# A change to a kernel

A Trainium2 kernel in Tile. Each change is traced through the code before it is run; then its result is given, and at the end why.

## The inputs

From the reference program:

~~~python
D_MODEL = 2048
BATCH = 1
SEQ = 256
DEPTH = 1
CTX_LEN = 256
GRID_W = 64
ATTN_HEADS = 8
ATTN_HEAD_DIM = 64
ATTN_VALUE_DIM = 2 * ATTN_HEAD_DIM
ATTN_WIDTH = ATTN_HEADS * ATTN_VALUE_DIM
QK_WIDTH = 2 * ATTN_HEADS * ATTN_HEAD_DIM
ROPE_THETA = 10000.0
Q_BLOCK = 128
POOL_WINDOWS = (2, 4, 8, 16)
POOL_GROUPS = len(POOL_WINDOWS)
POOL_WIDTH = D_MODEL // 2
POOL_GROUP_DIM = POOL_WIDTH // POOL_GROUPS
N_BRANCHES = 2
D_FF = 4 * D_MODEL
EPS = 1e-6
Q_OFF = 0
K_OFF = Q_OFF + QK_WIDTH
V_OFF = K_OFF + QK_WIDTH
P_OFF = V_OFF + ATTN_WIDTH
G_OFF = P_OFF + POOL_WIDTH
IN_WIDTH = G_OFF + N_BRANCHES * D_MODEL
kernel_name = "hybrid_diffattn_pool_dit_layer"
_drawn_inputs = setup_inputs
def setup_inputs(seed: int = 0) -> dict:
    key = jax.random.key(seed)
    ks = jax.random.split(key, 24)
    f32 = jnp.float32
    def nrm(k, shape, scale):
        return jax.random.normal(k, shape, f32) * scale
    return {
        "x": nrm(ks[0], (BATCH, SEQ, D_MODEL), 1.0),
        "c": nrm(ks[1], (BATCH, D_MODEL), 1.0),
        "ctx": nrm(ks[2], (BATCH, CTX_LEN, D_MODEL), 1.0),
        "c_ctx": nrm(ks[3], (D_MODEL,), 1.0),
        "w_mod": nrm(ks[4], (DEPTH, D_MODEL, 6 * D_MODEL), D_MODEL ** -0.5),
        "b_mod": nrm(ks[5], (DEPTH, 6 * D_MODEL), 0.02),
        "norm_attn_w": 1.0 + nrm(ks[6], (DEPTH, D_MODEL), 0.1),
        "w_in": nrm(ks[7], (DEPTH, D_MODEL, IN_WIDTH), D_MODEL ** -0.5),
        "q_norm_w": 1.0 + nrm(ks[8], (DEPTH, ATTN_HEAD_DIM), 0.1),
        "k_norm_w": 1.0 + nrm(ks[9], (DEPTH, ATTN_HEAD_DIM), 0.1),
        "lambda_q1": nrm(ks[10], (DEPTH, ATTN_HEAD_DIM), 0.1),
        "lambda_k1": nrm(ks[11], (DEPTH, ATTN_HEAD_DIM), 0.1),
        "lambda_q2": nrm(ks[12], (DEPTH, ATTN_HEAD_DIM), 0.1),
        "lambda_k2": nrm(ks[13], (DEPTH, ATTN_HEAD_DIM), 0.1),
        "subln_w": 1.0 + nrm(ks[14], (DEPTH, ATTN_VALUE_DIM), 0.1),
        "pool_w": nrm(ks[15], (DEPTH, POOL_GROUPS, POOL_GROUP_DIM, POOL_GROUP_DIM), POOL_GROUP_DIM ** -0.5),
        "pool_scale": 1.0 + nrm(ks[16], (DEPTH, POOL_WIDTH), 0.1),
        "w_a_up": nrm(ks[17], (DEPTH, ATTN_WIDTH, D_MODEL), ATTN_WIDTH ** -0.5),
        "w_b_up": nrm(ks[18], (DEPTH, POOL_WIDTH, D_MODEL), POOL_WIDTH ** -0.5),
        "w_o": nrm(ks[19], (DEPTH, D_MODEL, D_MODEL), D_MODEL ** -0.5),
        "norm_mlp_w": 1.0 + nrm(ks[20], (DEPTH, D_MODEL), 0.1),
        "w_ff1": nrm(ks[21], (DEPTH, D_MODEL, D_FF), D_MODEL ** -0.5),
        "w_ff2": nrm(ks[22], (DEPTH, D_FF, D_MODEL), D_FF ** -0.5),
    }
def setup_inputs(seed=0):
    import zlib
    import numpy as np
    out = dict(_drawn_inputs(seed))
    spreads = {}
    factors = {'q_norm_w': 4.508,
     'k_norm_w': 3.719,
     'lambda_q1': 200.0,
     'lambda_q2': 158.096,
     'lambda_k2': 8.0}
    for name, (base, spread) in spreads.items():
        noise = np.random.default_rng([zlib.crc32(name.encode()), seed]).standard_normal(out[name].shape)
        drawn = base * np.exp(spread * noise) if base else spread * noise
        out[name] = __import__('jax').numpy.asarray(drawn.astype(out[name].dtype))
    for name, factor in factors.items():
        out[name] = (out[name] * factor).astype(out[name].dtype)
    return out
~~~

## The kernel

This version passes the check below. Parts that the changes do not touch are left out, as marked.

~~~python
import math
from functools import partial
from contextlib import ExitStack
import numpy as np
import concourse.bass as bass
import concourse.tile as tile
from concourse import mybir
from concourse._compat import with_exitstack
F32 = mybir.dt.float32
F32R = mybir.dt.float32r
AF = mybir.ActivationFunctionType
ALU = mybir.AluOpType
AX = mybir.AxisListType
P = 128
D = 2048
KT = D // P
T = 256
NH = 8
EPS = 1e-6
LAM0 = 0.8 - 0.6 * math.exp(0.0)
SQ_MAX = 3.39e38
SUM_MAX = 3.385e38
EVERY = 4.4
WINDOWS = (2, 4, 8, 16)
PRM = {}
_o = 0
for _n, _w in (("ident", 128), ("c", 16), ("cc", 16), ("bca", 16), ("bsa", 16), ("nw", 16),
               ("pscale", 8), ("subln", 1), ("edge", 60), ("stack", 32)):
    PRM[_n] = (_o, _o + _w)
    _o += _w
PRM_W = _o
PRQ = {}
_o = 0
for _n, _w in (("cos", 128), ("sin", 128), ("wq", 64), ("wk", 64), ("lq1", 64), ("lk1", 64),
               ("lq2", 64), ("lk2", 64)):
    PRQ[_n] = (_o, _o + _w)
    _o += _w
PRQ_W = _o
@with_exitstack
def layer(ctx: ExitStack, tc, a, out):
    nc = tc.nc
    pool = ctx.enter_context(tc.tile_pool(name="sb", bufs=1))
    psum = ctx.enter_context(tc.tile_pool(name="ps", bufs=8, space=bass.MemoryType.PSUM))
    rows = ctx.enter_context(tc.tile_pool(name="rows", bufs=2, space=bass.MemoryType.DRAM))
    pe, gp = nc.tensor, nc.gpsimd
    pin = tc.keep_in_program_order
    ordered = [False]
    ordered_pe = [False]
    class Engine:
        def __init__(self, engine, flag):
            self.engine = engine
            self.flag = flag
        def __getattr__(self, name):
            emit = getattr(self.engine, name)
            return (lambda *a, **k: pin(emit(*a, **k))) if self.flag[0] else emit
    act, vec, pe, sp = Engine(nc.scalar, ordered), Engine(nc.vector, ordered), Engine(nc.tensor, ordered_pe), nc.sync
    def bank(name):
        return psum.tile([P, 512], F32, tag="ps", name=name)
    def work(name, shape=None, dt=F32):
        return pool.tile(shape or [P, 512], dt, tag="w2", name=name, bufs=9)
    def s16(name, shape, dt=F32):
        return pool.tile(shape, dt, tag="s16", name=name, bufs=7)
    def s8(name, shape, dt=F32):
        return pool.tile(shape, dt, tag="s8", name=name, bufs=2)
    def small(name, n):
        return pool.tile([P, 16], F32, tag="sm", name=name, bufs=12)[:, 0:n]
    def pairtile(name):
        return s16(name, [P, 2, 8, T], F32R)
    mods = {}
    late = [None]
    credit = [0.0]
    credit_rate = [0.0]
    waiting = []
    def later(n, fn):
        waiting.append([n, fn])
    def tick():
        for w in waiting:
            w[0] -= 1
        while waiting:
            due = [w for w in waiting if w[0] <= 0]
            if not due:
                break
            waiting.remove(due[0])
            due[0][1]()
    def flush():
        while waiting:
            waiting.pop(0)[1]()
    def raw_chunk(src, n=1024):
        raw = pool.tile([P, n], F32, tag="raw", name="raw", bufs=5)
        sp.dma_start(raw, src)
        return raw
    def chain(*gens):
        for g in gens:
            yield from g
    stream = []
    def plan(name, *idx, rate=0.0):
        stream.append(((name,) + idx, rate))
    for f in range(KT):
        for i in range(4):
            plan("w_m", f, i)
            if (f, i) == (9, 0):
                plan("prq")
        if f == 0:
            for i in range(4):
                plan("cT", i)
        if f % 2 == 0:
            plan("w_k", 0, f // 2)
            plan("w_q", 0, f // 2)
    FIRST_LOADS = len(stream)
    for n, g, rate in (("w_v", 0, 0.75), ("w_q", 1, 1.0), ("w_k", 1, 1.5), ("w_v", 1, 1.5)):
        for ch in range(8):
            plan(n, g, ch, rate=0.0 if (n, g) == ("w_v", 1) and ch < 3 else rate)
    for g in range(4):
        for i in range(4):
            plan("w_p", 2 * g + i // 2, i % 2, rate=0.5)
            if g > 1 and i == 1:
                plan("pool_w", g - 2)
    for g in range(4):
        for n, nk in (("w_gb_in", 8), ("w_b", 4), ("w_ga_in", 8), ("w_a", 4)):
            for ch in range(nk):
                plan(n, g, ch, rate=0.6)
                if g == 0 and n == "w_gb_in" and ch in (1, 7):
                    plan("pool_w", 2 if ch == 1 else 3)
    for g in range(4):
        for ch in range(8):
            plan("w_o", g, ch, rate=0.5 if g < 2 else 0.0)
            if ch % 4 == 0:
                plan("x", ch // 4, g)
    for b in range(9):
        if b == 0:
            for k in range(KT):
                plan("w_ff1a", k, rate=0.25 if k > 3 else 0.0)
        elif b < 8:
            for i in range(16):
                plan("w_ff1", 8 * b - 8 + i // 2, i % 2, rate=0.25)
        for g in range(4 if b > 0 else 0):
            for ch in range(4):
                plan("w_ff2", b - 1, g, ch, rate=0.25)
    AHEAD = 2
    FIRST_AHEAD = 6
    x1s = []
    first = []
    early = []
    def x1_tile():
        if not x1s:
            x1s.append(s16("x1", [P, 2, D]))
        return x1s[0]
    loaded = []
    done = [0]
    wide = [None]
    def mod_raw(f, i):
        home = f % 2 if f > 7 else f % 4
        if home == 0:
            return pool.tile([P, 1024], F32, tag="raw", name="raw", bufs=5)
        n = 2 if home == 1 else 4
        if i % n == 0:
            wide[0] = (s8 if home == 1 else s16)("raw", [P, n, 1024])
        return wide[0][:, i % n, :]
    def load_next():
        key, rate = stream[len(loaded)]
        src = a[key[0]]
        for i in key[1:]:
            src = src[i]
        if key[0] == "prq":
            nc.sync.dma_start(prq, src)
            loaded.append((key, None, None))
            return
        if key[0] in ("cT", "x"):
            dst = cT[:, 4 * key[1]:4 * key[1] + 4, :] if key[0] == "cT" else x1_tile()[:, key[1], key[2] * 512:key[2] * 512 + 512]
            nc.sync.dma_start(dst, src)
            loaded.append((key, None, None))
            return
        n = src.shape[-1]
        if key[0] == "w_m":
            raw = mod_raw(*key[1:])
            sp.dma_start(raw, src)
            loaded.append((key, raw, raw))
            return
        if key[0] in ("w_k", "w_q") and key[1] == 0:
            raw = pool.tile([P, n], F32, tag="aT", name="raw", bufs=2)
            sp.dma_start(raw, src)
            loaded.append((key, raw, raw))
            return
        raw = raw_chunk(src, n)
        if key == ("w_ff1a", 0):
            hi, lo = (pool.tile([P, n], F32R, tag="aT", name=nm, bufs=2) for nm in ("hi0", "lo0"))
        elif key == ("w_o", 3, 4):
            pair = s8("pair", [P, 2, 1024], F32R)
            hi, lo = pair[:, 0, :], pair[:, 1, :]
        elif key in (("w_ff1a", 2), ("w_ff1a", 3)):
            i = 2 * (key[1] - 2)
            if i == 0:
                early.append(s16("early", [P, 4, 1024], F32R))
            hi, lo = early[0][:, i, :], early[0][:, i + 1, :]
        elif key == ("w_ff1a", 1):
            halves = [[work(nm, dt=F32R) for nm in ("hi1", "lo1")] for _ in range(2)]
            for h in range(2):
                split(*halves[h], raw[:, h * 512:h * 512 + 512])
            loaded.append((key, *zip(*halves)))
            return
        else:
            hi = pool.tile([P, n], F32R, tag="whi", name="whi", bufs=3)
            lo = pool.tile([P, n], F32R, tag="wlo", name="wlo", bufs=3)
        act.copy(hi, raw)
        vec.tensor_sub(lo, raw, hi.bitcast(F32))
        loaded.append((key, hi, lo))
        credit[0] += rate if late[0] is not None else 0.0
        credit_rate[0] = rate
        while credit[0] >= 1.0:
            credit[0] -= 1.0
            if "gm" not in mods or mods["gm"] is not None or key[0] in ("w_ff1a", "w_ff1"):
                next(late[0], None)
    def wchunk(*key, ahead=AHEAD):
        while len(loaded) < min(done[0] + 1 + ahead, len(stream)) or loaded[done[0]][1] is None:
            if loaded and done[0] < len(loaded) and loaded[done[0]][1] is None:
                done[0] += 1
                continue
            load_next()
        got, hi, lo = loaded[done[0]]
        assert got == key, (got, key)
        loaded[done[0]] = None
        done[0] += 1
        tick()
        return hi, lo
    def first_chunk(*key):
        return wchunk(*key, ahead=min(FIRST_AHEAD, FIRST_LOADS - done[0] - 1))[0]
    def split(hi, lo, src):
        act.copy(hi, src)
        vec.tensor_sub(lo, src, hi.bitcast(F32))
    def mm3(o, l_hi, l_lo, r_hi, r_lo, start, stop):
        pe.matmul(o, l_hi, r_hi, start=start, stop=False)
        pe.matmul(o, l_hi, r_lo, start=False, stop=False)
        pe.matmul(o, l_lo, r_hi, start=False, stop=stop)
    def rsq(v, n, div, tag=None):
        mk = (lambda nm: small(nm, n)) if n <= 16 else (lambda nm: work(nm, [P, n]))
        y = mk(tag or "rq_y")
        pin(act.activation(y, v, AF.Ln, scale=div * 2.0 ** -64, bias=epsb))
        act.activation(y, y, AF.Exp, scale=-0.5, bias=ebias)
        t = mk("rq_t")
        vec.scalar_tensor_tensor(t, y, -0.5 * div, y, ALU.mult, ALU.mult)
        vec.scalar_tensor_tensor(t, v, EPS / div, t, ALU.add, ALU.mult)
        vec.scalar_tensor_tensor(y, t, 1.5, y, ALU.add, ALU.mult)
        return y
    prm = pool.tile([P, PRM_W], F32, tag="prm", name="prm")
    prq = pool.tile([P, PRQ_W], F32, tag="macc", name="prq", bufs=1)
    nc.sync.dma_start(prm, a["prm"])
    xT = s16("xT", [P, KT, T])
    cT = s16("cT", [P, KT, T])
    for i in range(4):
        nc.sync.dma_start(xT[:, 4 * i:4 * i + 4, :], a["xT"][i])
    def pr(name):
        lo, hi = PRM[name]
        return prm[:, lo:hi]
    def pq(name):
        lo, hi = PRQ[name]
        return prq[:, lo:hi]
    ident = pr("ident")
    ebias = pool.tile([P, 1], F32, tag="ebias", name="ebias")
    vec.memset(ebias, -32.0 * math.log(2.0))
    epsb = pool.tile([P, 1], F32, tag="epsb", name="epsb")
    vec.memset(epsb, EPS * 2.0 ** -64)
    mean = pool.tile([P, P], F32, tag="mean", name="mean")
    vec.memset(mean, 1.0 / P)
    sg = work("sg", [P, 32])
    act.activation(sg, prm[:, PRM["c"][0]:PRM["cc"][1]], AF.Sigmoid)
    tc.keep_in_program_order(act.preload_act_table_set("natural_log_exp_and_others"))
    sil = pool.tile([P, 2, KT], F32, tag="sil", name="sil")
    vec.tensor_mul(sil.rearrange("p a k -> p (a k)"), sg, prm[:, PRM["c"][0]:PRM["cc"][1]])
    cv = work("cv", [P, KT, 32])
    vec.memset(cv, 0.0)
    vec.tensor_copy(cv[:, :, 0:2], sil.rearrange("p a k -> p k a"))
    stack = pr("stack")
    vec.tensor_scalar(pr("bca"), pr("bca"), 1.0, None, ALU.add)
    bias2 = prm[:, PRM["bca"][0]:PRM["bsa"][1]].rearrange("p (a k) -> p a k", a=2)
    tabs = pool.tile([P, 4, 2, 64], F32, tag="tabs", name="tabs")
    wkt = pool.tile([P, 64], F32, tag="wkt", name="wkt")
    nlam = pool.tile([P, 1], F32, tag="nlam", name="nlam")
    sub8 = pool.tile([P, 1], F32, tag="sub8", name="sub8")
    vec.tensor_scalar(sub8, pr("subln"), 1.0 - LAM0, None, ALU.mult)
    def tables(part):
        if part == 0:
            vec.tensor_copy(wkt, pq("wk"))
            vec.tensor_scalar(pq("wq"), pq("wq"), 0.125, None, ALU.mult)
        if part < 2:
            wv = pq(("wq", "wk")[part])
            for t in range(2):
                vec.tensor_mul(tabs[:, 2 * part, t, :], pq("cos")[:, t * 64:t * 64 + 64], wv)
                so = tabs[:, 2 * part + 1, t, :].rearrange("p (a b f) -> p a b f", a=2, b=2)
                si = pq("sin")[:, t * 64:t * 64 + 64].rearrange("p (a b f) -> p a b f", a=2, b=2)
                wr = wv.rearrange("p (a b f) -> p a b f", a=2, b=2)
                for b in range(2):
                    vec.tensor_mul(so[:, :, b, :], si[:, :, b, :], wr[:, :, 1 - b, :])
            return
        lm = work("lm", [P, 2, 64])
        lam2 = small("lam2", 2)
        for i in range(2):
            vec.tensor_mul(lm[:, i, :], pq(f"lq{i + 1}"), pq(f"lk{i + 1}"))
        vec.reduce_sum(lam2, lm, axis=AX.X)
        act.activation(lam2, lam2, AF.Exp)
        vec.tensor_sub(nlam, lam2[:, 1:2], lam2[:, 0:1])
        vec.tensor_scalar(nlam, nlam, -LAM0, None, ALU.add)
    hL = [pairtile("hL0")]
    hC = [pairtile("hC0")]
    def act_slice(tiles, k, part):
        return tiles[k // 8][:, part, k % 8, :]
    def both(tiles, k):
        return tiles[k // 8][:, :, k % 8, :]
    def tok(tiles, k, part, t):
        return tiles[k // 8][:, part, k % 8, t * P:t * P + P]
    def mod_tile(f, ps):
        raws = [first_chunk("w_m", f, i) for i in range(4)]
        c = (f % 2) * T
        for i in range(4):
            for j in range(4):
                k = 4 * i + j
                pe.matmul(ps[32 * j:32 * j + 32, c:c + T], cv[:, k, :], raws[i][:, j * T:j * T + T],
                          start=k < 4, stop=k >= 12)
        blocks = work("blocks", [P, T])
        vec.transpose(blocks, ps[:, c:c + T])
        return blocks.rearrange("p (a g r) -> p a g r", a=2, g=4)
    def mod_columns(f, blocks):
        pt = bank("modT")
        for g in range(4):
            pe.matmul(pt[32 * g:32 * g + 32, 0:4], stack, blocks[:, :, g, 0:2], start=True, stop=True)
        c3 = small("col", 4).rearrange("p (a c) -> p a c", a=2)
        vec.tensor_add(c3, pt[:, 0:4].rearrange("p (a c) -> p a c", a=2), bias2[:, :, f:f + 1].broadcast_to([P, 2, 2]))
        vec.tensor_scalar(c3[:, 0, :], c3[:, 0, :], pr("nw")[:, f:f + 1], None, ALU.mult)
        return c3
    def hidden(f, c3):
        us = []
        for t, src in enumerate((xT, cT)[:len(rms)]):
            u = work("hw", [P, T])
            vec.scalar_tensor_tensor(u, src[:, f, :], c3[:, 0, t:t + 1], rms[t], ALU.mult, ALU.mult)
            us.append(u)
        for t, u in enumerate(us):
            add_shift(f, t, u, c3)
    def hidden_context(f, c3):
        u = work("hw", [P, T])
        vec.scalar_tensor_tensor(u, cT[:, f, :], c3[:, 0, 1:2], rms[1], ALU.mult, ALU.mult)
        add_shift(f, 1, u, c3)
    def add_shift(f, t, u, c3):
        ht, k8 = (hL, hC)[t][f // 8], f % 8
        bias = c3[:, 1, t:t + 1]
        act.activation(ht[:, 0, k8, :], u, AF.Identity, bias=bias)
        vec.scalar_tensor_tensor(ht[:, 1, k8, :], u, bias, ht[:, 0, k8, :].bitcast(F32), ALU.add, ALU.subtract)
    def tokens(nt):
        return [(hL, 0), (hL, 1), (hC, 0), (hC, 1)][:nt]
    def xmm(banks, toks, k, hi, lo, sl, first, last):
        for ps, (h, t) in zip(banks, toks):
            mm3(ps, tok(h, k, 0, t), tok(h, k, 1, t), hi[:, sl], lo[:, sl], first, last)
    def xstat(w, banks, toks, nk=8, last=1, more=0, held_back=None):
        for ch in range(nk - last + 1):
# ... lines 353 to 355 left out
            if ch == nk - last:
                order.sort(key=lambda o: o[2])
            groups = [order] if n == 1 else [[o for o in order if o[2] == t] for t in range(len(banks))]
            for group in groups:
                for part in range(2):
                    for i, kk, t in group:
                        k = 2 * (ch + i) + kk
                        h, tt = toks[t]
                        wt = chunks[i][part][:, kk * 512:kk * 512 + 512]
                        if part == 0:
                            pe.matmul(banks[t], tok(h, k, 0, tt), wt, start=k == 0, stop=False)
                            pe.matmul(banks[t], tok(h, k, 1, tt), wt, start=False, stop=False)
                        elif held_back is not None and group is groups[-1] and k >= 2 * nk - 3:
                            held_back.append(partial(pe.matmul, banks[t], tok(h, k, 0, tt), wt, start=False,
                                                     stop=k == 2 * nk - 1))
# ... lines 371 to 374 left out
    def qk_evac(ps, tt, g, dest, tab, wait):
        raw = work("qraw")
        act.copy(raw, ps)
        sq = work("qsq")
        act.activation(sq, ps, AF.Square)
        ss = small("qss", 8)
        vec.reduce_sum(ss, sq.rearrange("p (h d) -> p h d", d=64), axis=AX.X)
        r = rsq(ss, 8, 1.0 / 64)
        r3 = raw.rearrange("p (h d) -> p h d", d=64)
        vec.tensor_mul(r3, r3, r.unsqueeze(2).broadcast_to([P, 8, 64]))
        if tt < 2:
            sq3 = sq.rearrange("p (h d) -> p h d", d=64)
            for ax in range(2):
                for b in range(2):
                    o = ax * 32 + b * 16
                    i = ax * 32 + (1 - b) * 16
                    vec.tensor_mul(sq3[:, :, o:o + 16], r3[:, :, i:i + 16],
                                   tabs[:, tab + 1, tt, o:o + 16].unsqueeze(1).broadcast_to([P, 8, 16]))
            vec.tensor_mul(r3, r3, tabs[:, tab, tt, :].unsqueeze(1).broadcast_to([P, 8, 64]))
            gp.tensor_add(raw, raw, sq)
        else:
            vec.tensor_mul(r3, r3, wkt.unsqueeze(1).broadcast_to([P, 8, 64]))
        def turn():
            pt = bank("qkT")
            for i in range(4):
                pin(pe.transpose(pt[:, i * P:i * P + P], raw[:, i * P:i * P + P], ident))
            act.copy(dest[:, 4 * g:4 * g + 4, tt * P:tt * P + P], pt.rearrange("p (i t) -> p i t", t=P))
            turned[g] += 1
        later(wait, turn)
    def squares(src, i):
        sq = [work("sq") for _ in range(2)]
        for h in range(2):
            k = 4 * i + 2 * h
            act.activation(sq[h], src[:, k:k + 2, :].rearrange("p a t -> p (a t)"), AF.Square)
        return sq
    def square_sums(sq, sb, i):
        vec.tensor_add(sq[0], sq[0], sq[1])
        for h in range(2):
            pe.matmul(sb[:, 0:T], mean, sq[0][:, h * T:h * T + T], start=(i + h == 0), stop=(i + h == 4))
    fb = {}
    held = {}
    def product(n, k):
        w = "w_q" if n == "q" else "w_k"
        if w not in fb:
            fb[w] = [bank(f"{w}_{t}") for t in range(4 if n != "q" else 2)]
        hi, lo = held[w, k // 2]
        kk = k % 2
        for t in range(2):
            t4 = t + (2 if n == "kc" else 0)
            xmm([fb[w][t4]], [tokens(4)[t4]], k, hi, lo, slice(kk * 512, kk * 512 + 512), k == 0, k == KT - 1)
    cols = {}
    ordered_pe[0] = ordered[0] = True
    sb = bank("ssq")
# ... lines 428 to 431 left out
    def features(f):
        if f == 8:
            hL.append(pairtile("hL1"))
            hC.append(pairtile("hC1"))
        cols[f] = mod_columns(f, blocks[f])
        hidden(f, cols[f])
    def keep(w, j, raw):
        if w == "w_k":
            if not first:
                first.append(s16("first", [P, 4, 1024], F32R))
            i = 2 * (j % 2)
            held[w, j] = first[0][:, i, :], first[0][:, i + 1, :]
        else:
            held[w, j] = [pool.tile([P, 1024], F32R, tag=tag, name=tag, bufs=3) for tag in ("whi", "wlo")]
        split(*held[w, j], raw)
    for f in range(KT):
        if f % 2 == 0:
# ... lines 449 to 466 left out
        if f == 0:
            rms.append(rsq(sb[:, 0:T], T, P / D, "rms"))
            hidden_context(0, cols[0])
            product("kx", 0)
            product("q", 0)
# ... lines 472 to 486 left out
    def late_gen():
        for name in ("ga", "cm", "sm", "gm"):
            if name == "ga":
                dst = ga_bc
            elif name == "gm":
                mods["gm"] = None
                yield
                mods["gm"] = s8("gm_bc", [P, D])
                dst = mods["gm"]
            else:
                if "sb" not in mods:
                    mods["sb"] = s16("sb", [P, 2, D])
                dst = mods["sb"][:, 0 if name == "cm" else 1, :]
            for half in range(2):
                yield
                o = dst[:, half * 1024:half * 1024 + 1024]
                gp.memset(o, 0.0)
                nc.gpsimd.dma_start(o[0:1, :], a["b_" + name][half])
                norm_w = None
                for k in range(KT):
                    raw = raw_chunk(a["w_" + name][half, k])
                    if name == "cm" and k == 8:
                        norm_w = pool.tile([P, 1024], F32, tag="macc", name="nmw", bufs=1)[0:1, :]
                        nc.gpsimd.dma_start(norm_w, a["nmw"][half])
                    later(2 if credit_rate[0] < 1 else 1, partial(late_part, o, raw, k))
                    if k == KT - 1:
                        later(2 if credit_rate[0] < 1 else 1, partial(late_fold, o, norm_w, P // 2))
                    yield
    def late_part(o, raw, k):
        pin(vec.scalar_tensor_tensor(o, raw, sil[:, 0, k:k + 1], o, ALU.mult, ALU.add))
    def late_fold(o, norm_w, n):
        if n > 0:
            nc.gpsimd.dma_start(o[0:n, :], o[n:2 * n, :], accum_op=ALU.add)
            later(1, partial(late_fold, o, norm_w, n // 2))
            return
        if norm_w is not None:
            gp.tensor_scalar(o[0:1, :], o[0:1, :], 1.0, None, ALU.add)
            gp.tensor_mul(o[0:1, :], o[0:1, :], norm_w)
        row = rows.tile([1, 1024], F32, tag="row", name="row")
        nc.gpsimd.dma_start(row, o[0:1, :])
        later(1, lambda: nc.gpsimd.dma_start(o, row.broadcast_to([P, 1024])))
    late[0] = late_gen()
    v = s16("v", [P, 4, 1024])
    values = [0]
    def v_group(g):
        bs = [bank(f"v{g}_{t}") for t in range(4)]
        for ch, w in enumerate(xstat(("w_v", g), bs, tokens(4))):
            yield w if g == 0 or ch > 1 else 2 * ch
        for t in range(4):
            act.copy(v[:, t, g * 512:g * 512 + 512], bs[t])
        values[0] += 4
    def k_group(g):
        bs = [bank(f"k{g}_{t}") for t in range(4)]
        for ch, w in enumerate(xstat(("w_k", g), bs, tokens(4))):
            if ch < 7:
                yield w
        for t in range(4):
            qk_evac(bs[t], t, g, kT, 2, 3 + t)
        yield w
    def q_group(g):
        bs = [bank(f"q{g}_{t}") for t in range(2)]
        for _ in xstat(("w_q", g), bs, tokens(2)):
            yield 0
        for t in range(2):
            qk_evac(bs[t], t, g, qT, 0, 4 + t)
# ... lines 552 to 555 left out
    def scores(h, qt):
        pp, mx, sm = [], small("mx", 2), small("sm2", 2)
        bs = []
        for p in range(2):
            ps = bank("sc")
            sl = slice(64 * p, 64 * p + 64)
            pe.matmul(ps, qT[sl, h, qt * P:qt * P + P], kT[sl, h, :], start=True, stop=True)
            vec.reduce_max(mx[:, p:p + 1], ps, axis=AX.X, negate=True)
            bs.append(ps)
        for p in range(2):
            e = work("e")
            act.activation(e, bs[p], AF.Exp, bias=mx[:, p:p + 1], accum_out=sm[:, p:p + 1])
            pp.append(e)
        r = small("rs", 2)
        vec.reciprocal(r, sm)
        vec.tensor_mul(r[:, 1:2], r[:, 1:2], nlam)
        act.activation(pp[1], pp[1], AF.Copy, scale=r[:, 1:2])
        vec.scalar_tensor_tensor(pp[0], pp[0], r[:, 0:1], pp[1], ALU.mult, ALU.add)
        return pp[0]
    def a_transpose(h, qt, at):
        if qt == 0:
            aTs[h] = pool.tile([P, 4, T], F32, tag="aT", name="aT", bufs=2)
        pt = bank("aTp")
        for i in range(4):
            pin(pe.transpose(pt[:, i * P:i * P + P], at[:, i * P:i * P + P], ident))
        act.copy(aTs[h][:, :, qt * P:qt * P + P], pt.rearrange("p (i t) -> p i t", t=P))
    def av(h):
# ... lines 583 to 589 left out
        if h % 2 == 1:
            osb = work("osb")
            act.copy(osb, ps)
            sq = work("osq")
            act.activation(sq, ps, AF.Square)
            gp.tensor_scalar(sq, sq, SQ_MAX, None, ALU.min)
            def norm():
                sp = bank("osum")
                pin(pe.matmul(sp, mean, sq, start=True, stop=True))
                r = rsq(sp, 512, 1.0)
                vec.scalar_tensor_tensor(r, sp, SUM_MAX / P, r, ALU.is_lt, ALU.mult)
                vec.scalar_tensor_tensor(osb, osb, sub8, r, ALU.mult, ALU.mult)
                o2 = osb.rearrange("p (a t) -> p a t", t=T)
                split(oT[:, 0, h - 1:h + 1, :], oT[:, 1, h - 1:h + 1, :], o2)
                heads[0] += 2
            later(5, norm)
    def attention(h0, h1):
        units = [(h, qt) for h in range(h0, h1) for qt in range(2)]
        behind = []
        for u in units + [None, None]:
            while u and turned[u[0] // 4] < 6 or len(behind) == 2 and behind[0][1] == 1 and values[0] < behind[0][0]:
                yield
            if u:
                behind.append((*u, scores(*u)))
            if len(behind) > 2 or not u:
                h, qt, at = behind.pop(0)
                a_transpose(h, qt, at)
                if qt == 1 and h > h0:
                    av(h - 1)
            yield
# ... lines 620 to 654 left out
    def pool_diff(g, w, ps, sums):
        d = work("d")
        n0, n1 = w // 2, w // 2 - 1
        e0 = PRM["edge"][0] + sum(x - 1 for x in WINDOWS[:g]) * 2
        for i, s in enumerate(sums):
            pin(vec.tensor_mul(s[:, 0:n0], s[:, 0:n0], prm[:, e0:e0 + n0]))
            if n1:
                vec.tensor_mul(s[:, T - n1:T], s[:, T - n1:T], prm[:, e0 + n0:e0 + n0 + n1])
            sl = slice(i * T, i * T + T)
            vec.scalar_tensor_tensor(d[:, sl], s, 1.0 / w, ps[:, sl], ALU.mult, ALU.subtract)
        diff.append((work("dh", dt=F32R), work("dl", dt=F32R)))
        later(1, partial(split, *diff[-1], d))
# ... lines 667 to 680 left out
    def gates():
        for g in range(4):
# ... lines 683 to 706 left out
            later(4, partial(mix_turn, g, part[0]))
    def mix_turn(g, part):
        turn4(mix[g // 2], 4 * (g % 2), part)
    def turn4(m, k8, part):
        for i in range(2):
            pt = bank("turnT")
            for t in range(2):
                for kk in range(2):
                    f = (2 * i + kk) * P
                    pin(pe.transpose(pt[:, kk * T + t * P:kk * T + t * P + P], part[t][:, f:f + P], ident))
            k = k8 + 2 * i
            split(m[:, 0, k:k + 2, :], m[:, 1, k:k + 2, :], pt.rearrange("p (a t) -> p a t", t=T))
    def run(bulk, side, every):
        n = -every
        for w in bulk:
            n += w
            while n >= every:
                n -= every
                next(side, None)
# ... lines 726 to 731 left out
    def scaled(g):
        gs = slice(g * 512, g * 512 + 512)
        for t in range(2):
            vec.tensor_mul(yt[:, t, gs], x1[:, t, gs], mods["sb"][:, 0, gs])
    def projected(g, t, ps):
        gs = slice(g * 512, g * 512 + 512)
        tmp = work("xtmp")
        vec.tensor_mul(tmp, ps, ga_bc[:, gs])
        vec.tensor_add(x1[:, t, gs], tmp, x1[:, t, gs])
        sq = work("x1sq")
        act.activation(sq, x1[:, t, gs], AF.Square, accum_out=ssq[:, 4 * t + g:4 * t + g + 1])
    r2 = {}
    def norm2(t):
        rv = small("rv", 1)
        vec.reduce_sum(rv, ssq[:, 4 * t:4 * t + 4], axis=AX.X)
        r2[t] = rsq(rv, 1, 1.0 / D)
# ... lines 748 to 761 left out
    def shifted(kp, ts=(0, 1)):
        fs = slice(kp * T, kp * T + T)
        for t in ts:
            pin(nc.vector.scalar_tensor_tensor(yt[:, t, fs], yt[:, t, fs], r2[t], mods["sb"][:, 1, fs], ALU.mult, ALU.add))
    def hidden2(kp, ts=(0, 1)):
        turned2(kp, ts)()
# ... lines 768 to 778 left out
        src = pt.rearrange("p (a t) -> p a t", t=T)[:, :, sl]
        hi = ht[:, 0, k8:k8 + 2, sl]
# ... lines 781 to 784 left out
    def ff1_first(wo):
# ... lines 786 to 788 left out
        def products(k, t, hs=(0, 1)):
            hi, lo = chunks[k]
            for h in hs:
                whi, wlo = (w[h] if isinstance(w, tuple) else w[:, h * 512:h * 512 + 512] for w in (hi, lo))
                mm3(bs[t][h], tok(h2, k, 0, t), tok(h2, k, 1, t), whi, wlo, k == 0, k == KT - 1)
# ... lines 794 to 834 left out
        for h in range(2):
            part = []
            for t in range(2):
                r = work("relu")
                act.activation(r, bs[t][h], AF.Relu)
                gp.tensor_mul(r, r, r)
                part.append(r)
            later(3 + h, partial(turn4, at, 4 * h, part))
    def ff1(b):
        at = pairtile("act")
        acts[b] = at
        for i in range(4):
            s = work("f1s")
            for j in range(2):
                f = 8 * b - 8 + 2 * i + j
                ps = bank("f1")
                for kc in range(2):
                    hi, lo = wchunk("w_ff1", f, kc)
                    for kk in range(8):
                        k = 8 * kc + kk
                        pe.matmul(ps, hi[:, kk * P:kk * P + P], both(h2, k), start=k == 0, stop=False)
                    for kk in range(8):
                        k = 8 * kc + kk
                        pe.matmul(ps[:, T:2 * T], lo[:, kk * P:kk * P + P], act_slice(h2, k, 0), start=False,
                                  stop=k == KT - 1)
                c = work("f1c", [P, T])
                act.copy(c, ps[:, T:2 * T])
                vec.tensor_add(s[:, j * T:j * T + T], ps[:, 0:T], c)
            sq = work("rsq2")
            r = work("relu")
            act.activation(r, s, AF.Relu)
            gp.tensor_mul(sq, r, r)
            split(at[:, 0, 2 * i:2 * i + 2, :], at[:, 1, 2 * i:2 * i + 2, :], sq.rearrange("p (a t) -> p a t", t=T))
    def ff2(b):
        at = [acts[b]]
        for g in range(4):
            bs = [bank(f"f2_{t}") for t in range(2)]
            for _ in xstat(("w_ff2", b, g), bs, [(at, 0), (at, 1)], nk=4, last=2 if b == 7 and g == 3 else 1):
                pass
            gs = slice(g * 512, g * 512 + 512)
            for t in range(2):
# ... lines 876 to 879 left out
                else:
                    n = 256 if g == 3 else 512
                    for c in range(0, 512, n):
                        o = work("o", [P, n])
                        cs = slice(g * 512 + c, g * 512 + c + n)
                        vec.tensor_mul(o, bs[t][:, c:c + n], mods["gm"][:, cs])
                        vec.tensor_add(o, o, acc[:, t, cs])
                        nc.sync.dma_start(out[t * P:t * P + P, cs], o)
    ff1_first(bs)
    for b in range(8):
        if b < 7:
            ff1(b + 1)
        else:
            for g in range(4):
                gs = slice(g * 512, g * 512 + 512)
                for t in range(2):
                    gp.tensor_mul(acc[:, t, gs], acc[:, t, gs], mods["gm"][:, gs])
                    gp.tensor_add(acc[:, t, gs], acc[:, t, gs], x1[:, t, gs])
        ff2(b)
def _xs(w):
    k, n = w.shape
    return w.reshape(k // 256, 2, P, n // 512, 512).transpose(3, 0, 2, 1, 4).reshape(n // 512, k // 256, P, 1024)
def _ws(w):
    k, n = w.shape
    return w.reshape(k // 1024, 8, P, n // P, P).transpose(3, 0, 2, 1, 4).reshape(n // P, k // 1024, P, 1024)
def _ko(w):
    k, n = w.shape
    return w.reshape(k // P, P, n // 1024, 1024).transpose(2, 0, 1, 3)
def _cols(v):
    return v.reshape(-1, P).T
def _layout(inp):
    f = {k: np.asarray(v) for k, v in inp.items()}
    m = {}
    def put(name, arr):
        m[name] = np.ascontiguousarray(arr)
    for n, s in (("xT", "x"), ("cT", "ctx")):
        put(n, f[s][0].T.reshape(4, 4, P, T).transpose(0, 2, 1, 3))
    put("x", f["x"][0].reshape(2, P, 4, 512).transpose(0, 2, 1, 3))
    wm, bm = f["w_mod"][0], f["b_mod"][0]
    chunk = {n: slice(i * D, (i + 1) * D) for i, n in enumerate(("sa", "ca", "ga", "sm", "cm", "gm"))}
    both = np.stack([wm[:, chunk[n]].reshape(4, 4, P, KT, 128) for n in ("ca", "sa")], 4)
    put("w_m", both.transpose(3, 0, 2, 1, 4, 5).reshape(KT, 4, P, 1024))
    for n in ("ga", "cm", "sm", "gm"):
        put("w_" + n, _ko(wm[:, chunk[n]]))
        put("b_" + n, bm[chunk[n]].reshape(2, 1, 1024))
    put("nmw", f["norm_mlp_w"][0].reshape(2, 1, 1024))
    wi = f["w_in"][0]
    put("w_q", _xs(wi[:, 0:1024]))
    put("w_k", _xs(wi[:, 1024:2048]))
    put("w_v", _xs(wi[:, 2048:3072]))
    put("w_p", _ws(wi[:, 3072:4096]))
    put("w_ga_in", _xs(wi[:, 4096:6144]))
    put("w_gb_in", _xs(wi[:, 6144:8192]))
    put("pool_w", f["pool_w"][0].reshape(4, 2, P, T).transpose(0, 2, 1, 3).reshape(4, P, 512))
    put("w_a", _xs(f["w_a_up"][0]))
    put("w_b", _xs(f["w_b_up"][0]))
    put("w_o", _xs(f["w_o"][0]))
    put("w_ff1a", _ko(f["w_ff1"][0][:, :1024])[0])
    put("w_ff1", _ws(f["w_ff1"][0][:, 1024:]))
    w2 = f["w_ff2"][0].reshape(8, 1024, D)
    put("w_ff2", np.stack([_xs(w2[b]) for b in range(8)]))
    edge = []
    t = np.arange(T)
    for w in WINDOWS:
        cnt = np.clip(t + w // 2, 0, T) - np.clip(t - w // 2, 0, T)
        e = np.float32(w) / cnt.astype(np.float32)
        ee = np.concatenate([e[:w // 2], e[T - (w // 2 - 1):] if w > 2 else e[:0]])
        edge.append(np.concatenate([ee, np.zeros(2 * (w - 1) - len(ee), np.float32)]))
    edge = np.concatenate(edge)
    pc = {"ident": np.eye(P, dtype=np.float32), "c": _cols(f["c"][0]), "cc": _cols(f["c_ctx"]),
          "bsa": _cols(bm[chunk["sa"]]), "bca": _cols(bm[chunk["ca"]]), "nw": _cols(f["norm_attn_w"][0]),
          "pscale": _cols(f["pool_scale"][0]), "subln": f["subln_w"][0][:, None],
          "edge": np.broadcast_to(edge, (P, len(edge))), "stack": np.tile(np.eye(32, dtype=np.float32), (4, 1))}
    prm = np.zeros((P, PRM_W), np.float32)
    for n, v in pc.items():
        lo = PRM[n][0]
        prm[:, lo:lo + v.shape[1]] = v
    m["prm"] = prm
    inv = (np.float32(10000.0) ** (-np.arange(0, 32, 2, dtype=np.float32) / np.float32(32))).astype(np.float32)
    row = (t // 64).astype(np.float32)[:, None] * inv[None]
    col = (t % 64).astype(np.float32)[:, None] * inv[None]
    cos = np.concatenate([np.cos(row), np.cos(row), np.cos(col), np.cos(col)], 1)
    sin = np.concatenate([-np.sin(row), np.sin(row), -np.sin(col), np.sin(col)], 1)
    pc = {"cos": cos.reshape(2, P, 64).transpose(1, 0, 2).reshape(P, 128),
          "sin": sin.reshape(2, P, 64).transpose(1, 0, 2).reshape(P, 128),
          "wq": f["q_norm_w"], "wk": f["k_norm_w"], "lq1": f["lambda_q1"], "lk1": f["lambda_k1"],
          "lq2": f["lambda_q2"], "lk2": f["lambda_k2"]}
    prq = np.zeros((P, PRQ_W), np.float32)
    for n, v in pc.items():
        lo, hi = PRQ[n]
        prq[:, lo:hi] = np.broadcast_to(v, (P, hi - lo))
    m["prq"] = prq
    return m
def kernel(**inputs):
    import concourse.bacc as bacc
    from concourse.bass_utils import run_bass_kernel_spmd
    arrays = _layout(inputs)
    nc = bacc.Bacc("TRN2", target_bir_lowering=False, num_devices=1)
    aps = {n: nc.dram_tensor(f"in_{n}_dram", v.shape, mybir.dt.from_np(v.dtype), kind="ExternalInput").ap()
           for n, v in arrays.items()}
    out = nc.dram_tensor("out_0_dram", (T, D), F32, kind="ExternalOutput").ap()
    with tile.TileContext(nc) as tc:
        layer(tc, aps, out)
    r = run_bass_kernel_spmd(nc, [{f"in_{n}_dram": v for n, v in arrays.items()}], core_ids=[0])
    return r.results[0]["out_0_dram"].reshape(1, T, D)
~~~

## The check

Each version is built for the chip and then run in the instruction-level simulator with its race detector on. The run must end, and the outputs must be finite and agree with the reference within bounds. A version can fail by a data race, a semaphore race, a deadlock, NaN or inf, wrong values, a read of memory that it has not written, or a refusal by the build. The simulator fills memory that was never written with NaN and refuses most reads of bytes that still belong to an earlier tile. Tile gives a tile its slot at its first write; tiles of one tag take their slots in the order in which the code first writes them, while other ready work may be reordered; a deadlock over slots is found when the kernel is built. The race detector takes semaphore waits and drains, with what follows from them, as order. Queue order serves between TensorE's matmuls and transposes, except in the row-tile case below; on another engine it does not order a compute instruction's write after an earlier compute instruction's read, whatever the distance. It also counts as data races, when nothing orders them, two engines on one PSUM bank and 32-partition quadrant, reads included; two matmuls from different row tiles of one tiling mode into one bank and quadrant; and two Pool instructions in which different Q7 cores both read or both write the same 16 partitions, the cores being counted from each operand's start partition. A wait on an engine's compute instruction covers its earlier compute instructions. Most reads of SBUF or PSUM bytes last written under another tensor's name are refused, padding included.

## Change 1, to the kernel above

~~~diff
--- before.py
+++ after.py
@@ -24,15 +24,15 @@
 WINDOWS = (2, 4, 8, 16)
 PRM = {}
 _o = 0
-for _n, _w in (("ident", 128), ("c", 16), ("cc", 16), ("bca", 16), ("bsa", 16), ("nw", 16),
+for _n, _w in (("ident", 128), ("c", 16), ("cc", 16), ("bca", 16), ("bsa", 16), ("nw", 16), ("nmw", 16),
                ("pscale", 8), ("subln", 1), ("edge", 60), ("stack", 32)):
     PRM[_n] = (_o, _o + _w)
     _o += _w
 PRM_W = _o
 PRQ = {}
 _o = 0
-for _n, _w in (("cos", 128), ("sin", 128), ("wq", 64), ("wk", 64), ("lq1", 64), ("lk1", 64),
-               ("lq2", 64), ("lk2", 64)):
+for _n, _w in (("cos", 128), ("sin", 128), ("wk", 64), ("lq1", 64), ("lk1", 64),
+               ("wq", 64), ("lq2", 64), ("lk2", 64)):
     PRQ[_n] = (_o, _o + _w)
     _o += _w
 PRQ_W = _o
@@ -86,7 +86,7 @@
         while waiting:
             waiting.pop(0)[1]()
     def raw_chunk(src, n=1024):
-        raw = pool.tile([P, n], F32, tag="raw", name="raw", bufs=5)
+        raw = pool.tile([P, n], F32, tag="raw", name="raw", bufs=6)
         sp.dma_start(raw, src)
         return raw
     def chain(*gens):
@@ -151,7 +151,7 @@
     def mod_raw(f, i):
         home = f % 2 if f > 7 else f % 4
         if home == 0:
-            return pool.tile([P, 1024], F32, tag="raw", name="raw", bufs=5)
+            return pool.tile([P, 1024], F32, tag="raw", name="raw", bufs=6)
         n = 2 if home == 1 else 4
         if i % n == 0:
             wide[0] = (s8 if home == 1 else s16)("raw", [P, n, 1024])
@@ -162,7 +162,8 @@
         for i in key[1:]:
             src = src[i]
         if key[0] == "prq":
-            nc.sync.dma_start(prq, src)
+            for dst, names in prq:
+                nc.sync.dma_start(dst, src[:, PRQ[names[0]][0]:PRQ[names[-1]][1]])
             loaded.append((key, None, None))
             return
         if key[0] in ("cT", "x"):
@@ -242,7 +243,6 @@
         vec.scalar_tensor_tensor(y, t, 1.5, y, ALU.add, ALU.mult)
         return y
     prm = pool.tile([P, PRM_W], F32, tag="prm", name="prm")
-    prq = pool.tile([P, PRQ_W], F32, tag="macc", name="prq", bufs=1)
     nc.sync.dma_start(prm, a["prm"])
     xT = s16("xT", [P, KT, T])
     cT = s16("cT", [P, KT, T])
@@ -251,9 +251,6 @@
     def pr(name):
         lo, hi = PRM[name]
         return prm[:, lo:hi]
-    def pq(name):
-        lo, hi = PRQ[name]
-        return prq[:, lo:hi]
     ident = pr("ident")
     ebias = pool.tile([P, 1], F32, tag="ebias", name="ebias")
     vec.memset(ebias, -32.0 * math.log(2.0))
@@ -274,27 +271,28 @@
     bias2 = prm[:, PRM["bca"][0]:PRM["bsa"][1]].rearrange("p (a k) -> p a k", a=2)
     tabs = pool.tile([P, 4, 2, 64], F32, tag="tabs", name="tabs")
     wkt = pool.tile([P, 64], F32, tag="wkt", name="wkt")
+    wqt = pool.tile([P, 3, 64], F32, tag="wqt", name="wqt")
+    prq = ((tabs[:, 2:4], ("cos", "sin")), (wkt, ("wk",)), (mean, ("lq1", "lk1")), (wqt, ("wq", "lq2", "lk2")))
     nlam = pool.tile([P, 1], F32, tag="nlam", name="nlam")
     sub8 = pool.tile([P, 1], F32, tag="sub8", name="sub8")
     vec.tensor_scalar(sub8, pr("subln"), 1.0 - LAM0, None, ALU.mult)
     def tables(part):
         if part == 0:
-            vec.tensor_copy(wkt, pq("wk"))
-            vec.tensor_scalar(pq("wq"), pq("wq"), 0.125, None, ALU.mult)
+            vec.tensor_scalar(wqt[:, 0, :], wqt[:, 0, :], 0.125, None, ALU.mult)
         if part < 2:
-            wv = pq(("wq", "wk")[part])
+            wv = wkt if part else wqt[:, 0, :]
             for t in range(2):
-                vec.tensor_mul(tabs[:, 2 * part, t, :], pq("cos")[:, t * 64:t * 64 + 64], wv)
+                vec.tensor_mul(tabs[:, 2 * part, t, :], tabs[:, 2, t, :], wv)
                 so = tabs[:, 2 * part + 1, t, :].rearrange("p (a b f) -> p a b f", a=2, b=2)
-                si = pq("sin")[:, t * 64:t * 64 + 64].rearrange("p (a b f) -> p a b f", a=2, b=2)
+                si = tabs[:, 3, t, :].rearrange("p (a b f) -> p a b f", a=2, b=2)
                 wr = wv.rearrange("p (a b f) -> p a b f", a=2, b=2)
                 for b in range(2):
                     vec.tensor_mul(so[:, :, b, :], si[:, :, b, :], wr[:, :, 1 - b, :])
             return
         lm = work("lm", [P, 2, 64])
         lam2 = small("lam2", 2)
-        for i in range(2):
-            vec.tensor_mul(lm[:, i, :], pq(f"lq{i + 1}"), pq(f"lk{i + 1}"))
+        vec.tensor_mul(lm[:, 0, :], mean[:, 0:64], mean[:, 64:128])
+        vec.tensor_mul(lm[:, 1, :], wqt[:, 1, :], wqt[:, 2, :])
         vec.reduce_sum(lam2, lm, axis=AX.X)
         act.activation(lam2, lam2, AF.Exp)
         vec.tensor_sub(nlam, lam2[:, 1:2], lam2[:, 0:1])
@@ -502,12 +500,9 @@
                 o = dst[:, half * 1024:half * 1024 + 1024]
                 gp.memset(o, 0.0)
                 nc.gpsimd.dma_start(o[0:1, :], a["b_" + name][half])
-                norm_w = None
+                norm_w = pr("nmw")[:, 8 * half:8 * half + 8] if name == "cm" else None
                 for k in range(KT):
                     raw = raw_chunk(a["w_" + name][half, k])
-                    if name == "cm" and k == 8:
-                        norm_w = pool.tile([P, 1024], F32, tag="macc", name="nmw", bufs=1)[0:1, :]
-                        nc.gpsimd.dma_start(norm_w, a["nmw"][half])
                     later(2 if credit_rate[0] < 1 else 1, partial(late_part, o, raw, k))
                     if k == KT - 1:
                         later(2 if credit_rate[0] < 1 else 1, partial(late_fold, o, norm_w, P // 2))
@@ -519,11 +514,15 @@
             nc.gpsimd.dma_start(o[0:n, :], o[n:2 * n, :], accum_op=ALU.add)
             later(1, partial(late_fold, o, norm_w, n // 2))
             return
-        if norm_w is not None:
-            gp.tensor_scalar(o[0:1, :], o[0:1, :], 1.0, None, ALU.add)
-            gp.tensor_mul(o[0:1, :], o[0:1, :], norm_w)
         row = rows.tile([1, 1024], F32, tag="row", name="row")
-        nc.gpsimd.dma_start(row, o[0:1, :])
+        if norm_w is None:
+            nc.gpsimd.dma_start(row, o[0:1, :])
+        else:
+            cols = pool.tile([P, 8], F32, tag="nmc", name="nmc")
+            nc.gpsimd.dma_start(cols, o[0:1, :])
+            gp.tensor_scalar(cols, cols, 1.0, None, ALU.add)
+            gp.tensor_mul(cols, cols, norm_w)
+            nc.gpsimd.dma_start(row, cols)
         later(1, lambda: nc.gpsimd.dma_start(o, row.broadcast_to([P, 1024])))
     late[0] = late_gen()
     v = s16("v", [P, 4, 1024])
@@ -922,7 +921,6 @@
     for n in ("ga", "cm", "sm", "gm"):
         put("w_" + n, _ko(wm[:, chunk[n]]))
         put("b_" + n, bm[chunk[n]].reshape(2, 1, 1024))
-    put("nmw", f["norm_mlp_w"][0].reshape(2, 1, 1024))
     wi = f["w_in"][0]
     put("w_q", _xs(wi[:, 0:1024]))
     put("w_k", _xs(wi[:, 1024:2048]))
@@ -948,6 +946,7 @@
     edge = np.concatenate(edge)
     pc = {"ident": np.eye(P, dtype=np.float32), "c": _cols(f["c"][0]), "cc": _cols(f["c_ctx"]),
           "bsa": _cols(bm[chunk["sa"]]), "bca": _cols(bm[chunk["ca"]]), "nw": _cols(f["norm_attn_w"][0]),
+          "nmw": f["norm_mlp_w"][0].reshape(2, P, 8).transpose(1, 0, 2).reshape(P, 16),
           "pscale": _cols(f["pool_scale"][0]), "subln": f["subln_w"][0][:, None],
           "edge": np.broadcast_to(edge, (P, len(edge))), "stack": np.tile(np.eye(32, dtype=np.float32), (4, 1))}
     prm = np.zeros((P, PRM_W), np.float32)
~~~

### Trace

1. The hunks, in order.
 - `PRM` gains `nmw`, 16 columns; prm grows from 309 to 325 floats.
 - `PRQ` is reordered: cos, sin, wk, lq1, lk1, wq, lq2, lk2.
 - Tag `raw` goes from 5 to 6 slots in both places that allocate it.
 - The `prq` load becomes four DMAs, into `tabs[:, 2:4]`, `wkt`, `mean` and `wqt`.
 - The `prq` tile (tag macc) and `pq` are removed.
 - `wqt` [P,3,64] and the list `prq` are added.
 - `tables` reads the new homes.
 - `late_gen` takes `norm_w` from prm, and the macc tile `nmw` goes.
 - `late_fold` spreads the row over a [P,8] tile `nmc`, scales it and stores it to `row`.
 - The host drops the `nmw` array and packs it into `prm`.

2. PRM offsets. `bca` and `bsa` stay adjacent, so `bias2` still covers both. `c` and `cc` are also still adjacent. `pool_diff` takes `PRM["edge"][0]` from the dict, so it moves along. The host fills by name. This closes.

3. PRQ ranges: cos 0-128, sin 128-256, wk 256-320, lq1 320-384, lk1 384-448, wq 448-512, lq2 512-576, lk2 576-640. The four slices are 0:256, 256:320, 320:448 and 448:640. Their sizes of 256, 64, 128 and 192 match `tabs[:, 2:4]` (2x2x64), `wkt` (64), `mean` (128) and `wqt` (3x64). Two destinations have more dims than their sources, with equal elements per partition; the Trainium skill does not say whether the builder wants equal ranks, so a small doubt stays. The closure `prq` is bound before the first `wchunk` call that is printed, and `load_next` reaches it only at ("w_m", 9, 0), far into the stream.

4. `tables` in place. Does part 0 spoil cos or sin? With part 0, `2 * part` is 0, so it writes tabs 0 and 1 and reads 2 and 3. Part 1 writes `tabs[:, 2, t, :]` from itself times wk, then `so[:, :, b, :]` from `si[:, :, b, :]` of the same b, so each element is read at the address it replaces. The swap lies only in `wr[:, :, 1 - b, :]`, which is not written. `wkt` is wk itself, unscaled, as the removed copy gave. `wqt[:, 0, :]` is scaled by 0.125 once. All of this is right if part 0 precedes part 1; the calls are in left-out lines that the diff does not change, and the old form had part 0 write `wkt`.

5. The lambda operands. `lm[:, 0, :]` is `mean[:, 0:64]` times `mean[:, 64:128]`, that is lq1 times lk1. `lm[:, 1, :]` is `wqt[:, 1, :]` times `wqt[:, 2, :]`, lq2 times lk2. The products are correct once the DMA has landed, and Tile orders that read after the write.

6. `mean` has another owner. It is written by `vec.memset(mean, 1.0 / P)` at the start. Readers are `square_sums`, `pe.matmul(sb[:, 0:T], mean, ...)`, and `norm` in `av`: `pin(pe.matmul(sp, mean, sq, start=True, stop=True))`.
 Question: are all readers finished before the load at f = 9? For the input norms, `rms` and `hidden_context` are used at f = 0, so those sums are emitted before the stream reaches ("w_m", 9, 0); the look-ahead is six chunks and cannot span nine features. Tile then holds the DMA behind those reads. No race here.
 For `norm`, the answer is no. It is deferred with `later(5, norm)` inside attention, after the whole feature loop over f.
 Question: is `mean` set back to 1/P between? In the printed code the only memset of it is the first one, and the diff adds none after `tables(2)`. The left-out lines are unchanged from a version in which `mean` was never altered. So `mean` still holds lq1 in columns 0-63 and lk1 in 64-127, equal on all partitions.

7. Consequence in numbers. The matmul gives `sp[m, n]` = sum over k of mean[k, m] * sq[k, n]. It should be the same mean square in every row m. It becomes lq1[m] * S[n] for m < 64 and lk1[m-64] * S[n] above, with S the sum of squares of column n.
 `lambda_q1` is 0.1 times normals times 200, a spread of 20 with both signs; `lambda_k1` has spread 0.1 and both signs. About half of the 128 rows of sp are negative.
 `rsq(sp, 512, 1.0)` starts with `act.activation(y, v, AF.Ln, scale=div * 2.0 ** -64, bias=epsb)`. The bias is 1e-6 * 2^-64, too small to lift a negative sp of ordinary size, so Ln has a negative argument and returns NaN. Exp of NaN is NaN, and the three Newton lines multiply by it. The guard `vec.scalar_tensor_tensor(r, sp, SUM_MAX / P, r, ALU.is_lt, ALU.mult)` multiplies by 0 or 1, which keeps a NaN. Then `osb` is NaN, `split` passes it to `oT`, and the projection contracts over those features, spreading NaN to every output. Where lq1[m] * S overflows, the infinities only add to this.

8. The `late_fold` path. `cols` is local there, hiding the outer dict only inside the function. The source `o[0:1, :]` is 1024 in order and `cols` [P,8] takes element 8p+j. The host packs `reshape(2, P, 8).transpose(1, 0, 2)`, so columns 8*half to 8*half+8 hold the same index. `row` gets the same order back. The first DMA writes all of `cols`; the Pool operations follow on the same 128 partitions, core by core, and Tile inserts the waits. Both halves share one `nmc` slot, freed after the store to `row`. This is sound if the builder takes unequal DMA shapes of equal size.

9. Space, in bytes per partition, from printed tags: s16 114688, w2 18432, s8 16384, sm 768, raw 24576, aT 8192, whi and wlo 24576, prm 1300, mean 512, sil 128, tabs 2048, wkt 256, wqt 768, nmc 32, four scalars 16. The sum is 212676 against about 208 KiB in the Trainium skill's SBUF page. With tiles rounded to 32 bytes it is 212800, leaving next to nothing. Tiles with tags of their own in left-out lines cannot be added; net growth is about 864 if macc is gone. It is tight but not shown to overflow.

10. Ranking. The build risks in steps 3, 8 and 9 are only possible. The overwritten `mean` is certain on every schedule, because Tile keeps conflicting accesses in program order and nothing restores 1/P before `norm`. Since half of its columns are negative, the expected failure is NaN from Ln in the head norm rather than finite wrong values.

Verdict before the run: it produces NaN or inf (chance of passing: 3 in 100).

### Result

The version produced NaN or inf.

~~~text
NonfiniteError: dt.float32@osum_2808_set:[[512, 128], [1, 512]]_acted has 32768 nan elements, 50%
~~~

## Trying a fix

Steps 6 and 7 found it: `osum` is the bank that `norm` fills from `mean`, which still holds lq1 and lk1. The 32768 NaNs of 128 x 512 elements, 50%, equal 64 whole rows, as about half negative predicts. `mean` needs 1/P back once `tables` has read it.

~~~diff
--- before.py
+++ after.py
@@ -293,4 +293,5 @@
         lam2 = small("lam2", 2)
         vec.tensor_mul(lm[:, 0, :], mean[:, 0:64], mean[:, 64:128])
+        vec.memset(mean, 1.0 / P)
         vec.tensor_mul(lm[:, 1, :], wqt[:, 1, :], wqt[:, 2, :])
         vec.reduce_sum(lam2, lm, axis=AX.X)
~~~

The product is the last read of lq1 and lk1, and Tile makes the memset wait for it. `scores` needs `nlam`, so `tables(2)` precedes every `norm`, whose matmul then reads 1/P. No space is added, and the build already accepted the tight total and unequal DMA shapes. What remains is a fault that the NaN hid, chiefly in the `nmc` path of `late_fold` or in an unprinted reader of `mean`; both look unlikely. Chance of passing: 88 in 100.

The patched version passed the check.

The run confirms that `mean` was the only fault the check met, and that the `nmc` path gives values within bounds; the patched version was not run on a chip. Which rows were NaN stays unprinted, so "equal 64 whole rows" holds only as a count. The memset cures the fault and gives up no part of the change. It could as well stand later in `tables(2)`, after the product with `wqt`.

## Why change 1 failed

The rule that decides the case comes from the code: a tile whose old contents have a later reader may not be overwritten unless they are put back first. Tile orders the accesses by program order and brings no old value back. Before the change the parameters had their own `prq` tile of tag `macc`, so `mean` kept its constant to the end. A chip would be harmed, since the norm's weights are wrong whatever Ln returns; not run.

The trace in hindsight. Step 6 decided it, by following `mean` to its second reader `norm`; step 7 carried it to Ln. Both hold. The recount holds: prm 309 to 325 floats, 212676 bytes for the listed tags, net growth 864.

The program built and ran to `osum`, so the build doubts of steps 3, 8 and 9 (unequal DMA shapes, space) are settled for the builder; the patched version keeps the `nmc` path and six `raw` slots. That `nmc` gives right values is settled only by that version's pass.

Step 4 rests on left-out calls for the order of the parts, and step 6 on left-out lines not resetting `mean`. The pass with one added memset agrees with both.

To carry over. When a change parks loaded parameters in an existing constant tile, list every reader of that tile, deferred closures such as `norm` included, and check that none comes after the load unless the constant is written again first; Tile orders the accesses but does not bring the constant back.
